# Start-up of the first feed-forward phase: the first weight strips and token columns fetched, split and consumed in pieces, with evacuation and gain transposes moved

A Trainium2 kernel in raw Bass, reviewed for correctness before it was run.

## The reference

~~~python
import jax, jax.numpy as jnp
from jax import lax
import numpy as np
D_MODEL = 1024
BATCH = 1
SEQ = 512
DEPTH = 2
N_META = 16
BLOCK_Q = 128
N_HEADS_SB = 8
N_HEADS_FOX = 8
HEAD_DIM = D_MODEL // (N_HEADS_SB + N_HEADS_FOX)
D_SB = N_HEADS_SB * HEAD_DIM
D_FOX = N_HEADS_FOX * HEAD_DIM
D_IN_ATTN = 3 * D_SB + 3 * D_FOX + N_HEADS_FOX
D_FF = 2816
POOL_WINDOWS = (2, 4, 8, 16)
N_POOL_GROUPS = len(POOL_WINDOWS)
POOL_GROUP = D_MODEL // N_POOL_GROUPS
RMS_EPS = 1e-6
N_EVEN = (DEPTH + 1) // 2
N_ODD = DEPTH // 2
kernel_name = "hybrid_stickbreak_fox_pool_macaron"
def rms_norm(x, g):
    xf = x.astype(jnp.float32)
    y = xf * lax.rsqrt(jnp.mean(xf * xf, axis=-1, keepdims=True) + RMS_EPS)
    return (y * g.astype(jnp.float32)).astype(x.dtype)
def swiglu(h, w_in, w_out):
    u = h @ w_in
    gate, up = u[..., :D_FF], u[..., D_FF:]
    return (jax.nn.silu(gate) * up) @ w_out
def attn_mixer(h, w_in, b_f, w_out):
    B, L, _ = h.shape
    proj = h @ w_in
    offs = np.cumsum([0, D_SB, D_SB, D_SB, D_FOX, D_FOX, D_FOX])
    def heads(i, n):
        t = proj[..., offs[i]:offs[i + 1]]
        return t.reshape(B, L, n, HEAD_DIM).transpose(0, 2, 1, 3)
    qa, ka, va = heads(0, N_HEADS_SB), heads(1, N_HEADS_SB), heads(2, N_HEADS_SB)
    qb, kb, vb = heads(3, N_HEADS_FOX), heads(4, N_HEADS_FOX), heads(5, N_HEADS_FOX)
    f_logit = proj[..., offs[6]:]
    log_f = jax.nn.log_sigmoid(f_logit.astype(jnp.float32) + b_f.astype(jnp.float32))
    c = jnp.cumsum(log_f, axis=1).transpose(0, 2, 1)
    scale = HEAD_DIM ** -0.5
    starts = [0] + list(range(N_META, L, BLOCK_Q))
    ends = starts[1:] + [L]
    out_sb, out_fox = [], []
    for q0, q1 in zip(starts, ends):
        tpos = jnp.arange(q0, q1)[:, None]
        spos = jnp.arange(q1)[None, :]
        strict = spos < tpos
        causal = spos <= tpos
        z = jnp.einsum('bhqd,bhkd->bhqk', qa[:, :, q0:q1], ka[:, :, :q1]).astype(jnp.float32) * scale
        log_not = jnp.where(strict, jax.nn.log_sigmoid(-z), 0.0)
        rest = lax.cumsum(log_not, axis=3, reverse=True) - log_not
        a_w = jnp.where(strict, jnp.exp(jax.nn.log_sigmoid(z) + rest), 0.0)
        out_sb.append(jnp.einsum('bhqk,bhkd->bhqd', a_w.astype(va.dtype), va[:, :, :q1]))
        s = jnp.einsum('bhqd,bhkd->bhqk', qb[:, :, q0:q1], kb[:, :, :q1]).astype(jnp.float32) * scale
        s = s + c[:, :, q0:q1, None] - c[:, :, None, :q1]
        p = jax.nn.softmax(jnp.where(causal, s, -jnp.inf), axis=-1)
        out_fox.append(jnp.einsum('bhqk,bhkd->bhqd', p.astype(vb.dtype), vb[:, :, :q1]))
    o_sb = jnp.concatenate(out_sb, axis=2).transpose(0, 2, 1, 3).reshape(B, L, D_SB)
    o_fox = jnp.concatenate(out_fox, axis=2).transpose(0, 2, 1, 3).reshape(B, L, D_FOX)
    return jnp.concatenate([o_sb, o_fox], axis=-1) @ w_out
def pool_mixer(h, w_pool, scale):
    B, L, _ = h.shape
    hf = h.astype(jnp.float32).reshape(B, L, N_POOL_GROUPS, POOL_GROUP)
    cs0 = jnp.concatenate([jnp.zeros((B, 1, N_POOL_GROUPS, POOL_GROUP), jnp.float32),
                           jnp.cumsum(hf, axis=1)], axis=1)
    t = jnp.arange(L)
    pooled = []
    for g, w in enumerate(POOL_WINDOWS):
        cg = cs0[:, :, g]
        upper = cg[:, 1:]
        lower = jnp.concatenate([jnp.zeros((B, w - 1, POOL_GROUP), jnp.float32),
                                 cg[:, :L - w + 1]], axis=1)
        cnt = jnp.minimum(t + 1, w).astype(jnp.float32)[None, :, None]
        pooled.append((upper - lower) / cnt - hf[:, :, g])
    p = jnp.stack(pooled, axis=2).astype(h.dtype)
    y = jnp.einsum('blgc,gcd->blgd', p, w_pool).reshape(B, L, D_MODEL)
    return y * scale
def setup_inputs(seed: int = 0) -> dict:
    key = jax.random.key(seed)
    ks = jax.random.split(key, 20)
    f32 = jnp.float32
    nrm = lambda k, shp, s: jax.random.normal(k, shp, f32) * s
    return {
        "x": nrm(ks[0], (BATCH, SEQ, D_MODEL), 1.0),
        "meta_tokens": nrm(ks[1], (N_META, D_MODEL), 1.0),
        "g_ffn1": 1.0 + nrm(ks[2], (DEPTH, D_MODEL), 0.02),
        "w_ffn1_in": nrm(ks[3], (DEPTH, D_MODEL, 2 * D_FF), D_MODEL ** -0.5),
        "w_ffn1_out": nrm(ks[4], (DEPTH, D_FF, D_MODEL), D_FF ** -0.5),
        "g_mix": 1.0 + nrm(ks[5], (DEPTH, D_MODEL), 0.02),
        "g_ffn2": 1.0 + nrm(ks[6], (DEPTH, D_MODEL), 0.02),
        "w_ffn2_in": nrm(ks[7], (DEPTH, D_MODEL, 2 * D_FF), D_MODEL ** -0.5),
        "w_ffn2_out": nrm(ks[8], (DEPTH, D_FF, D_MODEL), D_FF ** -0.5),
        "w_attn_in": nrm(ks[9], (N_EVEN, D_MODEL, D_IN_ATTN), D_MODEL ** -0.5),
        "b_forget": 2.0 + nrm(ks[10], (N_EVEN, N_HEADS_FOX), 0.1),
        "w_attn_out": nrm(ks[11], (N_EVEN, D_SB + D_FOX, D_MODEL), (D_SB + D_FOX) ** -0.5),
        "w_pool": nrm(ks[12], (N_ODD, N_POOL_GROUPS, POOL_GROUP, POOL_GROUP), POOL_GROUP ** -0.5),
        "pool_scale": 1.0 + nrm(ks[13], (N_ODD, D_MODEL), 0.02),
        "g_final": 1.0 + nrm(ks[14], (D_MODEL,), 0.02),
    }
def reference(x, meta_tokens, g_ffn1, w_ffn1_in, w_ffn1_out, g_mix, g_ffn2,
              w_ffn2_in, w_ffn2_out, w_attn_in, b_forget, w_attn_out,
              w_pool, pool_scale, g_final):
    B = x.shape[0]
    meta = jnp.broadcast_to(meta_tokens[None].astype(x.dtype), (B, N_META, D_MODEL))
    h = jnp.concatenate([meta, x], axis=1)
    for layer in range(DEPTH):
        h = h + 0.5 * swiglu(rms_norm(h, g_ffn1[layer]), w_ffn1_in[layer], w_ffn1_out[layer])
        u = rms_norm(h, g_mix[layer])
        i = layer // 2
        if layer % 2 == 0:
            h = h + attn_mixer(u, w_attn_in[i], b_forget[i], w_attn_out[i])
        else:
            h = h + pool_mixer(u, w_pool[i], pool_scale[i])
        h = h + 0.5 * swiglu(rms_norm(h, g_ffn2[layer]), w_ffn2_in[layer], w_ffn2_out[layer])
    return rms_norm(h, g_final)[:, N_META:]
_drawn_inputs = setup_inputs
def setup_inputs(seed=0):
    import zlib
    import numpy as np
    out = dict(_drawn_inputs(seed))
    spreads = {}
    factors = {'g_ffn1': 4.646,
     'g_mix': 3.177,
     'g_ffn2': 5.957,
     'b_forget': 49.592,
     'pool_scale': 18.685,
     'g_final': 8.22}
    for name, (base, spread) in spreads.items():
        noise = np.random.default_rng([zlib.crc32(name.encode()), seed]).standard_normal(out[name].shape)
        drawn = base * np.exp(spread * noise) if base else spread * noise
        out[name] = __import__('jax').numpy.asarray(drawn.astype(out[name].dtype))
    for name, factor in factors.items():
        out[name] = (out[name] * factor).astype(out[name].dtype)
    return out
~~~

## The kernel before

This version passed the check below.

Parts that the change does not touch are left out, as marked.

~~~python
import concourse.bass as bass
from concourse import mybir
from contextlib import ExitStack
import numpy as np
F32 = mybir.dt.float32
F32R = mybir.dt.float32r
ACT = mybir.ActivationFunctionType
ALU = mybir.AluOpType
AXX = mybir.AxisListType.X
P = 128
D = 1024
DK = D // P
META = 16
SEQ = 512
T = META + SEQ
HALF = T // 2
FF = 2816
FT = FF // P
BLOCKS = [8, 8, 6]
PLAIN_LATE, PLAIN = 6, 4
OUT_BANK = [3, 0, 1, 2, 0, 1, 2, 3]
KH = DK // 2
HALF_K = KH * P
HD = 64
NH = 8
SCALE = HD ** -0.5
WINDOWS = (2, 4, 8, 16)
EPS = 1e-6
RING = 4
UNIT = 8 * P
AHEAD = 2
QT = 5
MASKED = -3.0e38
BAND = P + max(WINDOWS) - 1
STEPS = 8
# ... lines 36 to 80 left out
def trunk(nc, x, meta_tokens, g_ffn1, w_ffn1_in, w_ffn1_out, g_mix, g_ffn2, w_ffn2_in, w_ffn2_out,
          w_attn_in, b_forget, w_attn_out, w_pool, pool_scale, g_final, out):
    PHASES, UNITS = plan()
# ... lines 84 to 86 left out
    with ctx:
        def sb(name, shape, dt=F32, at=ctx):
            return at.enter_context(nc.sbuf_tensor(name, shape, dt))
        def sem(name):
            return ctx.enter_context(nc.semaphore(name))
# ... lines 92 to 171 left out
        c_dram = nc.dram_tensor("c_dram", [4, NH, T], F32).ap()
        qk_dram = nc.dram_tensor("qk_dram", [2, 16, P, T], F32).ap()
        B = ((b0_hi, b0_lo), (b1_hi, b1_lo))
        psum = [ctx.enter_context(nc.psum_tensor(f"pair{i}", [P, 2, 512], F32)) for i in range(4)]
        landed = [sem(f"landed{i}") for i in range(RING)]
        hi_ready = sem("hi_ready")
        lo_ready = sem("lo_ready")
        unit_done = sem("unit_done")
        drained = sem("drained")
        silu_ready = sem("silu_ready")
        hid_ready = sem("hid_ready")
        act_hi_ready = sem("act_hi_ready")
        act_ready = sem("act_ready")
        xg_hi_ready = sem("xg_hi_ready")
        xg_ready = sem("xg_ready")
        sq_ready = sem("sq_ready")
        sq_added = sem("sq_added")
        sums_done = sem("sums_done")
        root_ready = sem("root_ready")
        rinv_ready = sem("rinv_ready")
        x_landed = [sem(f"x_landed{i}") for i in range(4)]
        meta_landed = sem("meta_landed")
        meta_turned = sem("meta_turned")
        meta_drained = sem("meta_drained")
        first_landed = sem("first_landed")
        rows_landed = sem("rows_landed")
        consts = sem("consts")
        consts2 = sem("consts2")
        gains_t = sem("gains_t")
        gains_ready = sem("gains_ready")
        turned = sem("turned")
        x_drained = sem("x_drained")
        zeroed = sem("zeroed")
        y_turned = sem("y_turned")
        y_apart = sem("y_apart")
        y_first = sem("y_first")
        y_second = sem("y_second")
        y_stored = sem("y_stored")
        x_blocks = sem("x_blocks")
        b_hi = sem("b_hi")
# ... lines 212 to 240 left out
        FINAL_X = PHASES[-1].x0
# ... lines 242 to 286 left out
        FIRST_S = 384
        FIRST_T = 2 * P
# ... lines 289 to 312 left out
        OPERANDS = (B11, B21, B22)
        T_ORDER = (B22, B12, B11, B21)
# ... lines 315 to 317 left out
        TERMS = ((w_hi, 0), (w_hi, 1), (w_lo, 0))
        FFNS = [ph for ph in PHASES if ph.kind == "ffn"]
# ... lines 320 to 652 left out
        def attn_dve(dve, ph, split, tail, inverse, X, A):
            dve.wait_ge(wf_split, 1)
            nc.vector.tensor_tensor(wf_lo[:, :, :], wf_raw[:, :, :], wf_hi[:, :, :], ALU.subtract).then_inc(wf_split, 1)
            def qk_low(qi):
                dve.wait_ge(qk_high_done, qi + 1)
                nc.vector.tensor_tensor(qk_lo[qi % 2][:, :], qk_tmp[qi % 2][:, :], qk_hi[qi % 2][:, :],
                                        ALU.subtract).then_inc(qk_low_done, 1)
            for u in range(24):
                n, j, i = ph.n0 + u, u % RING, u // RING
# ... lines 662 to 683 left out
                elif u == 4:
                    dve.wait_ge(fg_act, 3)
                    dve.wait_ge(fg_step, 3)
                    nc.vector.scalar_tensor_tensor(fg, fg, 0.0, fg_abs, ALU.min, ALU.subtract).then_inc(fg_step, 1)
                    dve.wait_ge(fg_step, 4)
                    nc.vector.tensor_tensor_scan(fg_sum, fg_one, fg, 0.0, ALU.mult, ALU.add).then_inc(fg_step, 1)
                elif u == 8:
                    dve.wait_ge(c_high, 2)
                    nc.vector.tensor_tensor(c_parts[:, 1, :], fg_sum, c_parts[:, 0, :], ALU.subtract).then_inc(c_low, 1)
                    nc.vector.tensor_tensor(c_parts[:, 3, :], c_parts[:, 0, :], fg_sum, ALU.subtract).then_inc(c_low, 1)
            for r in range(0, QT, 2):
                v_turned_out(dve, r, nc.vector.tensor_copy)
            def dve_step(hp, g, first):
# ... lines 697 to 731 left out
                nc.vector.tensor_tensor(sp_lo[g % 2][:, 0:w], softplus[g % 2][:, 0:w], sp_hi[g % 2][:, 0:w],
                                        ALU.subtract).then_inc(sp_low, 1)
                dve.wait_ge(p_exp, c + 1)
                nc.vector.reciprocal(stats[:, g % 2, 2:3], stats[:, g % 2, 1:2]).then_inc(p_inv, 1)
# ... lines 736 to 747 left out
            def fox_turned(hp, g):
# ... lines 749 to 754 left out
                nc.vector.tensor_copy(turned_p[s][:, :, :],
                                      src[:, 0:(s + 2) * P].rearrange("p (b q) -> p b q", q=P)).then_inc(pt_out, 1)
            def o_lower(hp):
                for kind in range(2):
                    dve.wait_ge(o_hi, 3 * hp + kind + 1)
                    nc.vector.tensor_tensor(o_tile(X[1], hp, kind), o_main[:, kind, :], o_tile(X[0], hp, kind),
                                            ALU.subtract).then_inc(o_split, 1)
                dve.wait_ge(o_hi, 3 * hp + 3)
                nc.vector.tensor_tensor(o_firsts(X[1], hp), o_first, o_firsts(X[0], hp), ALU.subtract).then_inc(o_split, 1)
            def dve_drain():
                fox_turned(NH // 2 - 1, 7)
# ... lines 766 to 777 left out
                    nc.vector.tensor_tensor(hm, pair_of(j), hm, ALU.add).then_inc(drained, 1)
                    if j < 3:
                        split(n + AHEAD + 1, (j + AHEAD + 1) % RING)
                    dve.wait_ge(drained, n + 1)
                    tail(m, ph.x0 + m, ph.xg0 + m, A, ph.gain, 0)
        def wait_apart(eng, sem_, count):
            if not isinstance(count, int):
                count = eng.to_reg(count)
            eng.wait_ge(consts, 8)
            eng.wait_ge(sem_, count)
        def splits_of(first, j):
            return [[3, 4], [4], [], []][j] if first else [AHEAD]
        def qk_index(u):
            return u if u < 8 else u - 4 if 12 <= u < 20 else None
        def z_pair(a):
            return (a + 1) % 4
        @block.sync
        def _(sp):
            def fetch_x(c):
                cols = slice(c * 2 * P, (c + 1) * 2 * P)
                sp.dma_start(x_in[:, :, cols], x[0, :, cols].rearrange("(a p) d -> p a d", p=P)).then_inc(x_landed[c], 16)
            fetch_x(0)
            sp.dma_start(meta_in[:, :], meta_tokens).then_inc(meta_landed, 16)
            def strip(w, r0, nk, c0, width=P):
                return w[r0:r0 + nk * P, bass.ds(c0, width)].rearrange("(k p) c -> p k c", p=P)
            def dst(j, nk, width=P):
                return raw[j][:, 0:nk * width].rearrange("p (k c) -> p k c", c=width)
            def fetch_to(n, j, nk, src, width=P, free=None):
                if not isinstance(n, int) or n >= RING:
                    sp.wait_ge(lo_ready, n - RING + 1 if free is None else free)
                sp.dma_start(dst(j, nk, width), src).then_inc(landed[j], 16)
            for ph in PHASES:
                if ph.kind == "ffn":
                    wi, wo = w_in[ph.which][ph.layer], w_out[ph.which][ph.layer]
                    for n0, t0, f0, nf, plain, pairs in ph.blocks:
                        for u in range(2 * plain):
                            if n0 == 0 and u == 3:
                                for c in range(1, 4):
                                    fetch_x(c)
                            fetch_to(n0 + u, u % RING, DK, strip(wi, 0, DK, (f0 + u // 2) * P + (u % 2) * FF))
                        for p in pairs:
                            free = pairs[p.head - 2].n + 2 if p.head >= 2 else None
                            for r in range(2):
                                fetch_to(p.n + r, (p.n + r) % RING, DK, strip(wi, 0, DK, (f0 + p.f) * P + r * FF), P, free)
                        n1 = n0 + 2 * nf
                        for m in range(DK):
                            free = pairs[m // 2 - 2].n + 2 if m < RING else None
                            fetch_to(n1 + m, m % RING, nf, strip(wo, f0 * P, nf, m * P), P, free)
                elif ph.kind == "attn":
                    sp.dma_start(wf_raw[:, :, :], w_attn_in[0, :, 6 * SEQ:6 * SEQ + NH].rearrange("(k p) c -> p k c", p=P))\
                      .then_inc(fg_landed, 16)
                    sp.dma_start(bf_col[:, :], b_forget.rearrange("l h -> h l")).then_inc(fg_landed, 16)
                    for u in range(24):
                        fetch_to(ph.n0 + u, u % RING, DK, strip(w_attn_in[0], 0, DK, u * P))
                    for i in range(2):
                        for j in range(4):
                            fetch_to(ph.n0 + 24 + 4 * i + j, j, DK, strip(w_attn_out[0], 0, DK, (4 * i + j) * P))
                        if i == 0:
                            stage_heads(sp, ph)
                else:
                    for j in range(4):
                        fetch_to(ph.n0 + j, j, 2, w_pool[0, j].rearrange("(k p) c -> p k c", p=P), 2 * P)
            for t in range(SEQ // P):
                for half, done in ((0, y_first), (1, y_second)):
                    cols = slice(half * 512, (half + 1) * 512)
                    sp.wait_ge(done, t + 1)
                    sp.dma_start(out[0, t * P:(t + 1) * P, cols], y_out[:, t, cols]).then_inc(y_stored, 16)
            sp.wait_ge(y_stored, 32 * (SEQ // P))
        def land_wait(eng, n, j):
            eng.wait_ge(landed[j], (n - j) * (16 // RING) + 16)
        @block.scalar
        def _(act):
            act.dma_start(first_rows[:, :], g_ffn1.rearrange("l (m p) -> (l m) p", p=P)).then_inc(first_landed, 16)
            act.dma_start(gain_rows[0:16, :], g_mix.rearrange("l (m p) -> (l m) p", p=P)).then_inc(rows_landed, 16)
            act.dma_start(gain_rows[16:32, :], g_ffn2.rearrange("l (m p) -> (l m) p", p=P)).then_inc(rows_landed, 16)
            act.dma_start(gain_rows[32:40, :], g_final.rearrange("(m p) -> m p", p=P)).then_inc(rows_landed, 16)
            act.dma_start(gain_rows[40:48, :], pool_scale.rearrange("l (m p) -> (l m) p", p=P)).then_inc(rows_landed, 16)
            def split(n, j):
                if isinstance(n, int) and n >= UNITS:
                    return
                land_wait(act, n, j)
                if not isinstance(n, int) or n >= RING:
                    act.wait_ge(unit_done, n - RING + 1)
                nc.scalar.activation(w_hi[j][:, :], raw[j][:, :], ACT.Copy).then_inc(hi_ready, 1)
            def tail(m, x1, X, gain, lo):
                v = h[:, m, lo:T]
                if gain is not None:
                    nc.scalar.activation(X[0][:, m, lo:T], v, ACT.Copy,
                                         scale=gains[:, gain * DK + m:gain * DK + m + 1] if isinstance(m, int)
                                         else gains[:, bass.ds(m + gain * DK, 1)]).then_inc(xg_hi_ready, 1)
                elif lo:
                    nc.scalar.activation(y_gained[:, m * SEQ:(m + 1) * SEQ], v, ACT.Copy,
                                         scale=gains[:, G_FINAL * DK + m:G_FINAL * DK + m + 1]).then_inc(scaled, 1)
                wait_apart(act, sq_added, x1)
                nc.scalar.activation(sq[:, lo:T], v, ACT.Square).then_inc(sq_ready, 1)
            def root(s, last):
                act.wait_ge(sums_done, s + 1)
                lo = META if last else 0
                nc.scalar.activation(tok(sq[:, :], last), pair_of(3, last), ACT.Sqrt, scale=1.0 / D,
                                     bias=eps_col[:, 0:1]).then_inc(root_ready, 1)
            def copied(dst, src):
                return nc.scalar.activation(dst, src, ACT.Copy)
            def b_high(ph, fi):
# ... lines 881 to 890 left out
            def a_high(p):
                land_wait(act, p.n, p.n % RING)
                if p.head:
                    act.wait_ge(p2_done, p.s)
                else:
                    act.wait_ge(unit_done, last_in(p.n, 0) + 1)
                copied(w_hi[0][:, :], raw[p.n % RING]).then_inc(hi_ready, 1)
            def s23_high(p):
                if p.head:
# ... lines 900 to 902 left out
                act.wait_ge(s2_done, p.s + 1)
                copied(w_hi[1][:, :], S23).then_inc(s23_hi, 1)
            def s14_high(p, prev):
                act.wait_ge(s4_done, p.s + 1)
                if prev is None:
                    act.wait_ge(unit_done, last_in(p.n, 2) + 1)
                else:
                    act.wait_ge(p5_done, p.s)
                    act.wait_ge(unit_done, prev.n + 1)
                copied(w_hi[2][:, :], s14(p.q)).then_inc(s14_hi, 1)
            def a22_high(p, two_before):
                land_wait(act, p.n + 1, (p.n + 1) % RING)
                if two_before is not None:
                    act.wait_ge(unit_done, two_before.n + 2)
                elif p.head == 0:
                    act.wait_ge(unit_done, last_in(p.n, 3) + 1)
                copied(a22(w_hi, p.q), raw_pair(p.n)[:, 3, :]).then_inc(hi_ready, 1)
            def c12_silu(ph, p):
                act.wait_ge(unit_done, p.n + 1)
# ... lines 922 to 975 left out
            def u2_copy(ph, p):
                w = width(ph.last)
                act.wait_ge(p6_done, p.s + 1)
                copied(parts[:, U2[p.q], 0:w], psum[0][:, p.q, 0:w]).then_inc(u2_out, 1)
            def pair_act(ph, A, pairs, p, lo, plain):
                w = width(ph.last)
                prev = pairs[p.head - 1] if p.head else None
# ... lines 983 to 999 left out
                if prev is not None:
                    c12_silu(ph, prev)
                if nxt is not None:
                    s23_high(nxt)
                else:
                    act.wait_ge(p7_done, p.s + 1)
                    split(n1 + 1, 1)
                if prev is not None:
                    hid_high(A, prev, lo)
                act.wait_ge(c11_out, p.s + 1)
                nc.scalar.activation(silu[:, times(ph.last, 0)], gate[:, times(ph.last, 0)],
                                     ACT.Silu).then_inc(silu_first, 1)
                act.wait_ge(p5_done, p.s + 1)
                if prev is not None:
                    act.wait_ge(drained, prev.n + 1)
                copied(parts[:, U4_PART, 0:w], psum[0][:, p.q, 0:w]).then_inc(u4_out, 1)
            act.wait_ge(consts, 8)
            nc.scalar.preload_act_table_set("sqrt_and_others")
            split(0, 0)
            act.wait_ge(gains_ready, 1)
            act.wait_ge(meta_drained, 1)
            for m in range(DK):
                act.wait_ge(x_drained, m + 1)
                tail(m, m, B[0], G_FFN1[0], 0)
                if m == 0:
                    split(1, 1)
                    split(2, 2)
            for ph in PHASES:
                X, A = B[ph.swapped], B[not ph.swapped]
                lo = META if ph.last else 0
                if ph.kind == "ffn":
                    fi = FFNS.index(ph)
                    for b, (n0, t0, f0, nf, plain, pairs) in enumerate(ph.blocks):
                        if plain:
                            plain_act(ph, fi, X, A, n0, t0, 2 * plain, pairs[0], lo)
                        for p in pairs:
                            pair_act(ph, A, pairs, p, lo, plain)
                        last_p = pairs[-1]
                        c12_silu(ph, last_p)
                        hid_high(A, last_p, lo)
                        n1 = n0 + 2 * nf
                        final = b == len(ph.blocks) - 1
                        if final:
                            nc.scalar.preload_act_table_set("sqrt_and_others")
                            split(n1 + AHEAD, AHEAD)
# ... lines 1045 to 1082 left out
            act.wait_ge(y_turned, 4)
            nc.scalar.activation(y_out[:, 3, 0:512], psum[3][:, 1, :], ACT.Copy).then_inc(y_apart, 1)
            act.wait_ge(sums_done, len(PHASES) + 1)
            nc.scalar.activation(root_col[:, 0:4], psum[3][:, 1, 0:4], ACT.Sqrt, scale=1.0 / D,
                                 bias=eps_col[:, 0:1]).then_inc(root_ready, 1)
            act.wait_ge(rinv_ready, len(PHASES) + 1)
            for t in range(SEQ // P):
                src = psum[t][:, 1, :] if t < 3 else y_out[:, 3, 0:512]
                nc.scalar.activation(y_out[:, t, 0:512], src, ACT.Copy, scale=rinv_col[:, t:t + 1]).then_inc(y_first, 1)
        @block.vector
        def _(dve):
            def split(n, j):
                if isinstance(n, int) and n >= UNITS:
                    return
                dve.wait_ge(hi_ready, n + 1)
                nc.vector.tensor_tensor(w_lo[j][:, :], raw[j][:, :], w_hi[j][:, :], ALU.subtract).then_inc(lo_ready, 1)
            def tail_gained(m, xg1, X, gain, lo):
                if gain is not None:
                    dve.wait_ge(xg_hi_ready, xg1 + 1)
                    g = gains[:, gain * DK + m:gain * DK + m + 1] if isinstance(m, int) else gains[:, bass.ds(m + gain * DK, 1)]
                    nc.vector.scalar_tensor_tensor(X[1][:, m, lo:T], h[:, m, lo:T], g, X[0][:, m, lo:T],
                                                   ALU.mult, ALU.subtract).then_inc(xg_ready, 1)
            def tail_sum(x1, lo):
                dve.wait_ge(sq_ready, x1 + 1)
                dve.wait_ge(sq_added, x1)
# ... lines 1108 to 1128 left out
            def b_low(ph, fi):
                for i, blk in enumerate(OPERANDS):
                    dve.wait_ge(b_hi, 3 * fi + i + 1)
                    nc.vector.tensor_tensor(b_part(blocks_lo, i, ph.last), b_part(blocks_x, blk, ph.last),
                                            b_part(blocks_hi, i, ph.last), ALU.subtract).then_inc(b_lo, 1)
            def t_sum(ph, fi, i):
                def blk(b):
# ... lines 1136 to 1138 left out
                if i == 0:
                    nc.vector.tensor_tensor(blk(B11), blk(B11), blk(B12), ALU.subtract).then_inc(t_sums, 1)
                elif i == 1:
                    nc.vector.tensor_tensor(blk(B12), blk(B12), blk(B22), ALU.subtract).then_inc(t_sums, 1)
                elif i == 2:
                    nc.vector.scalar_tensor_tensor(blk(B22), blk(B11), -1.0, blk(B22), ALU.mult,
                                                   ALU.subtract).then_inc(t_sums, 1)
                else:
                    nc.vector.tensor_tensor(blk(B21), blk(B21), blk(B22), ALU.add).then_inc(t_sums, 1)
            def t_low(ph, fi, X, i):
                dve.wait_ge(t_hi, 4 * fi + i + 1)
                nc.vector.tensor_tensor(t_part(X, 1, i, ph.last), b_part(blocks_x, T_ORDER[i], ph.last),
                                        t_part(X, 0, i, ph.last), ALU.subtract).then_inc(t_lo, 1)
            def weight_sums_13(p):
                land_wait(dve, p.n, p.n % RING)
                land_wait(dve, p.n + 1, (p.n + 1) % RING)
                count_ge(dve, s23_lo, p.s)
                count_ge(dve, s14_lo, p.s - 1)
# ... lines 1157 to 1165 left out
            def a_low(p):
                dve.wait_ge(hi_ready, p.n + 1)
                nc.vector.tensor_tensor(w_lo[0][:, :], raw[p.n % RING], w_hi[0][:, :], ALU.subtract).then_inc(lo_ready, 1)
            def a22_low(p):
# ... lines 1170 to 1193 left out
            def hid_low(A, p, lo):
                dve.wait_ge(act_hi_ready, p.t + 1)
                nc.vector.tensor_tensor(A[1][:, p.f, lo:T], hid[:, lo:T], A[0][:, p.f, lo:T],
                                        ALU.subtract).then_inc(act_ready, 1)
            def gate_out(ph, n):
                dve.wait_ge(unit_done, n + 1)
# ... lines 1200 to 1210 left out
            def plain_low(A, f, t, lo):
                dve.wait_ge(act_hi_ready, t + 1)
                nc.vector.tensor_tensor(A[1][:, f, lo:T], hid[:, lo:T], A[0][:, f, lo:T], ALU.subtract).then_inc(act_ready, 1)
            def plain_dve(ph, fi, X, A, n0, t0, units, p, lo):
                split(n0 + 3, 3)
# ... lines 1216 to 1283 left out
                a22_low(p)
            def pair_dve(ph, fi, X, A, pairs, p, plain, lo):
                w = width(ph.last)
                prev = pairs[p.head - 1] if p.head else None
# ... lines 1288 to 1312 left out
                if nxt is not None:
                    s23_low(nxt)
                else:
                    split(n1 + 1, 1)
                if prev is not None:
                    hid_low(A, prev, lo)
                dve.wait_ge(p7_done, p.s + 1)
                dve.wait_ge(u4_out, p.s + 1)
                count_ge(dve, act_ready, p.t)
                nc.vector.tensor_tensor(hid[:, times(ph.last, 1)], psum[2][:, p.q, 0:w], parts[:, U4_PART, 0:w],
                                        ALU.subtract).then_inc(drained, 1)
            nc.vector.memset(sumsq[:, :], 0.0).then_inc(zeroed, 1)
            dve.wait_ge(zeroed, 1)
            dve.wait_ge(gains_t, 1)
            nc.vector.tensor_copy(gains[:, 0:2 * DK], psum[2][:, 0, 0:2 * DK]).then_inc(gains_ready, 1)
            dve.wait_ge(meta_turned, 1)
            nc.vector.tensor_copy(h[:, :, 0:META], psum[2][:, 1, 0:DK * META].rearrange("p (m t) -> p m t", m=DK))\
              .then_inc(meta_drained, 1)
            def evacuate_x(m):
                dve.wait_ge(turned, m + 1)
                nc.vector.tensor_copy(h[:, m, META:T], psum[3][:, m % 2, :]).then_inc(x_drained, 1)
            evacuate_x(0)
            dve.wait_ge(gains_ready, 1)
            dve.wait_ge(meta_drained, 1)
            split(0, 0)
            tail_gained(0, 0, B[0], G_FFN1[0], 0)
            split(1, 1)
            dve.wait_ge(gains_t, 2)
            nc.vector.tensor_copy(gains[:, 2 * DK:8 * DK], psum[2][:, 0, 2 * DK:8 * DK]).then_inc(gains_ready, 1)
            split(2, 2)
            evacuate_x(1)
            tail_sum(0, 0)
            for m in range(1, DK):
                dve.wait_ge(x_drained, m + 1)
                tail_gained(m, m, B[0], G_FFN1[0], 0)
                if m + 1 < DK:
                    evacuate_x(m + 1)
                tail_sum(m, 0)
            for ph in PHASES:
                X, A = B[ph.swapped], B[not ph.swapped]
                lo = META if ph.last else 0
                if ph.kind == "ffn":
                    fi = FFNS.index(ph)
                    for b, (n0, t0, f0, nf, plain, pairs) in enumerate(ph.blocks):
                        if plain:
                            plain_dve(ph, fi, X, A, n0, t0, 2 * plain, pairs[0], lo)
                        for p in pairs:
                            pair_dve(ph, fi, X, A, pairs, p, plain, lo)
                        last_p = pairs[-1]
                        c21_hid(ph, last_p, lo)
                        hid_low(A, last_p, lo)
                        n1 = n0 + 2 * nf
                        final = b == len(ph.blocks) - 1
                        if final:
                            split(n1 + AHEAD, AHEAD)
                        def add_out(m):
                            dve.wait_ge(unit_done, n1 + m + 1)
# ... lines 1370 to 1439 left out
        def _(pe):
            def product(n, j, nk, rhs, last, ready=None, ready0=0):
                pe.wait_ge(lo_ready, n + 1)
                if not isinstance(n, int) or n >= RING:
                    pe.wait_ge(drained, n - RING + 1)
# ... lines 1445 to 1455 left out
            def out_first(n, rhs):
                pe.wait_ge(lo_ready, n + 1)
                pe.wait_ge(drained, n - RING + 1)
                for k in (0, 1, 2, 4, 5, 6, 3, 7):
# ... lines 1460 to 1467 left out
                mm.then_inc(unit_done, 1)
            def out_steps(n1, m, k0, k1, nk, rhs, last, t0):
                slot, bank_of = m % RING, psum[OUT_BANK[m]]
                for k in range(k0, k1):
# ... lines 1472 to 1482 left out
            def last_plain(n, j, rhs, last):
                pe.wait_ge(lo_ready, n + 1)
                pe.wait_ge(drained, n - RING + 1)
                for k in range(DK):
# ... lines 1487 to 1514 left out
            def fourth_product(ph, fi, X, p):
                if p.head == 0:
                    pe.wait_ge(t_lo, 4 * fi + T4 + 1)
                pe.wait_ge(lo_ready, p.n + 2)
                pe.wait_ge(drained, p.n + 1)
                x = psum[2][:, p.q, 0:width(ph.last)]
                seventh(x, 3, p.q * HALF_K, t_operand(X, T4, ph.last), ph.last, False).then_inc(unit_done, 1)
            def pair_pe(ph, fi, X, pairs, p):
# ... lines 1523 to 1525 left out
                y, x, z = (psum[i][:, p.q, 0:w] for i in range(3))
                pe.wait_ge(lo_ready, p.n + 1)
                if two is not None:
                    pe.wait_ge(silu_ready, two.t + 1)
# ... lines 1530 to 1565 left out
            def pool_pe(ph, X):
# ... lines 1567 to 1576 left out
                for g in range(4):
                    pe.wait_ge(lo_ready, n0 + g + 1)
                    pe.wait_ge(xg_ready, xg_base(ph) - DK + 2 * g + 2)
                    for a in range(2):
# ... lines 1581 to 1616 left out
                            pe.wait_ge(z_second, QT)
                        c0 = max(t - META, 0)
                        b0 = META if a == 0 else 0
                        cols = min(BAND - b0, SEQ - c0)
                        mm = nc.tensor.matmul(psum[m // 2][:, m % 2, c0:c0 + cols], z_tok[0:kn, a, m * P:(m + 1) * P],
                                              b[0:kn, b0:b0 + cols], start=(a == 0), stop=True, skip_group_check=True)
                    mm.then_inc(pool_done, 1)
            def sums(s, x1, n, last):
                pe.wait_ge(sq_added, x1)
                if n > 0:
                    pe.wait_ge(drained, n)
                for bank, c0, cols, t0 in halves(last):
                    mm = nc.tensor.matmul(psum[3][:, bank, c0:c0 + cols], ones[:, :], sumsq[:, t0:t0 + cols],
                                          start=True, stop=True)
                mm.then_inc(sums_done, 1)
            pe.wait_ge(consts, 8)
            pe.wait_ge(consts2, 1)
            def turn_x(m):
                if m % 2 == 0:
                    pe.wait_ge(x_landed[m // 2], 16)
                if m >= 2:
                    pe.wait_ge(x_drained, m - 1)
                for a in range(SEQ // P):
                    mm = nc.tensor.transpose(psum[3][:, m % 2, a * P:(a + 1) * P], x_in[:, a, m * P:(m + 1) * P], ident[:, :])
                mm.then_inc(turned, 1)
            turn_x(0)
            pe.wait_ge(first_landed, 16)
            nc.tensor.transpose(psum[2][:, 0, 0:2 * DK], first_rows[:, :], ident[0:2 * DK, 0:2 * DK]).then_inc(gains_t, 1)
            pe.wait_ge(meta_landed, 16)
            for m in range(DK):
                mm = nc.tensor.transpose(psum[2][:, 1, m * META:(m + 1) * META], meta_in[:, m * P:(m + 1) * P],
                                         ident[0:META, 0:META])
            mm.then_inc(meta_turned, 1)
            turn_x(1)
            pe.wait_ge(rows_landed, 64)
            pe.wait_ge(gains_ready, 1)
            nc.tensor.transpose(psum[2][:, 0, 2 * DK:8 * DK], gain_rows[:, :], ident[0:6 * DK, 0:6 * DK]).then_inc(gains_t, 1)
            pe.wait_ge(gains_ready, 2)
            pe.wait_ge(meta_drained, 1)
            def first_three(ph, X):
                for j in range(3):
                    pe.wait_ge(lo_ready, ph.n0 + j + 1)
                    if ph.n0 > 0:
                        pe.wait_ge(drained, ph.n0 + j - RING + 1)
                for k in range(DK):
                    if not ph.late and k == 2:
                        sums(ph.s0, ph.x0, ph.n0, ph.last)
                    pe.wait_ge(xg_ready, xg_base(ph) - DK + k + 1)
                    if ph.n0 == 0 and k + 2 < DK:
                        turn_x(k + 2)
                    blk = slice(k * P, (k + 1) * P)
                    for j in range(3):
                        for w, v in ((w_hi, 0), (w_hi, 1), (w_lo, 0)):
                            for bank, c0, cols, t0 in halves(ph.last):
                                mm = nc.tensor.matmul(psum[j][:, bank, c0:c0 + cols], w[j][:, blk],
                                                      X[v][:, k, t0:t0 + cols],
                                                      start=(k == 0 and w is w_hi and v == 0),
                                                      stop=(k == DK - 1 and w is w_lo))
                        if k == DK - 1:
                            mm.then_inc(unit_done, 1)
                            if j == 0 and ph.late:
                                sums(ph.s0, ph.x0, ph.n0, ph.last)
            for ph in PHASES:
                X, A = B[ph.swapped], B[not ph.swapped]
                if ph.kind == "ffn":
                    fi = FFNS.index(ph)
                    for b, (n0, t0, f0, nf, plain, pairs) in enumerate(ph.blocks):
                        if plain:
                            first_three(ph, X)
                            pe.wait_ge(root_ready, ph.s0 + 1)
                            for u in range(3, 2 * plain - 1):
# ... lines 1688 to 1693 left out
                        n1 = n0 + 2 * nf
                        pe.wait_ge(lo_ready, n1 + 1)
                        pe.wait_ge(drained, last_in(n0, 3) + 1 if not plain and n0 > 0 else n0 + 2 * plain)
                        out_steps(n1, 0, 0, 2, nf, A, ph.last, t0)
                        third_product(ph, last_p)
                        fourth_product(ph, fi, X, last_p)
                        out_steps(n1, 0, 2, nf - 1, nf, A, ph.last, t0)
                        pe.wait_ge(lo_ready, n1 + 2)
                        pe.wait_ge(silu_ready, last_p.t + 1)
                        out_steps(n1, 1, 0, 2, nf, A, ph.last, t0)
                        out_steps(n1, 0, nf - 1, nf, nf, A, ph.last, t0)
                        for m in range(1, DK):
                            pe.wait_ge(lo_ready, n1 + m + 1)
                            if m == 2:
                                pe.wait_ge(c11_out, last_p.s + 1)
# ... lines 1709 to 1733 left out
        def _(pool):
            for t in (ident, neg_tri, causal):
                nc.gpsimd.memset(t[:, :], {id(ident): 0.0, id(neg_tri): -1.0, id(causal): 0.0}[id(t)]).then_inc(consts, 1)
            nc.gpsimd.memset(ones[:, :], 1.0).then_inc(consts, 1)
            nc.gpsimd.memset(neg_ones[:, :], -1.0).then_inc(consts, 1)
# ... lines 1739 to 1748 left out
            for ph in PHASES:
# ... lines 1750 to 1774 left out
                for i, s in enumerate((0, 3)):
                    pool.wait_ge(first_zero, 3 + i)
                    nc.gpsimd.memset(probs_pad(s), 0.0).then_inc(first_zero, 1)
                def mask(t, g, done):
                    _, q0, nq = stick_tile(g)
                    if g % 4 == 0:
# ... lines 1781 to 1785 left out
                    nc.gpsimd.affine_select(out=own, in_=own, compare_op=ALU.is_gt, fill=0.0, base=ahead,
                                            pattern=[[1, P - ahead]], channel_multiplier=-1).then_inc(done, 1)
                def weight_mask(hp, g):
                    wait_apart(pool, w_done, STEPS * hp + g + 1)
# ... lines 1790 to 1818 left out
_INS = ["x", "meta_tokens", "g_ffn1", "w_ffn1_in", "w_ffn1_out", "g_mix", "g_ffn2", "w_ffn2_in", "w_ffn2_out",
        "w_attn_in", "b_forget", "w_attn_out", "w_pool", "pool_scale", "g_final"]
def kernel(**inputs):
# ... lines 1822 to 1825 left out
    for name in _INS:
        a = np.ascontiguousarray(inputs[name])
        arrays[f"in_{name}"] = a
        args.append(nc.dram_tensor(f"in_{name}", a.shape, mybir.dt.from_np(a.dtype), kind="ExternalInput").ap())
    out = nc.dram_tensor("out_y", (1, SEQ, D), F32, kind="ExternalOutput").ap()
# ... lines 1831 to 1834 left out
~~~

## The change

The change shortens the start of the kernel by letting the first matmuls begin before three whole weight strips have landed. The first three strips arrive in pieces of two, two and four K-tiles, interleaved with the columns of `x`. ScalarE and VectorE split each piece into high and low parts, and TensorE waits only for the piece that the current `k` needs. Evacuation of the turned `x` tiles moves from VectorE to ScalarE for all but the first, `meta_in` moves to the scalar queue, and the second gain transpose moves into the `k` loop on a free PSUM bank.

~~~diff
--- before.py
+++ after.py
@@ -189,8 +189,14 @@
         sums_done = sem("sums_done")
         root_ready = sem("root_ready")
         rinv_ready = sem("rinv_ready")
         x_landed = [sem(f"x_landed{i}") for i in range(4)]
+        first_pieces = [sem(f"first_pieces{i}") for i in range(3)]
+        second_pieces = sem("second_pieces")
+        hi_first = sem("hi_first")
+        lo_first = sem("lo_first")
+        hi_second = sem("hi_second")
+        lo_second = sem("lo_second")
         meta_landed = sem("meta_landed")
         meta_turned = sem("meta_turned")
         meta_drained = sem("meta_drained")
         first_landed = sem("first_landed")
@@ -792,29 +798,39 @@
         def z_pair(a):
             return (a + 1) % 4
         @block.sync
         def _(sp):
-            def fetch_x(c):
-                cols = slice(c * 2 * P, (c + 1) * 2 * P)
+            def fetch_x(c, m0, m1):
+                cols = slice(m0 * P, m1 * P)
                 sp.dma_start(x_in[:, :, cols], x[0, :, cols].rearrange("(a p) d -> p a d", p=P)).then_inc(x_landed[c], 16)
-            fetch_x(0)
-            sp.dma_start(meta_in[:, :], meta_tokens).then_inc(meta_landed, 16)
             def strip(w, r0, nk, c0, width=P):
                 return w[r0:r0 + nk * P, bass.ds(c0, width)].rearrange("(k p) c -> p k c", p=P)
             def dst(j, nk, width=P):
                 return raw[j][:, 0:nk * width].rearrange("p (k c) -> p k c", c=width)
             def fetch_to(n, j, nk, src, width=P, free=None):
                 if not isinstance(n, int) or n >= RING:
                     sp.wait_ge(lo_ready, n - RING + 1 if free is None else free)
                 sp.dma_start(dst(j, nk, width), src).then_inc(landed[j], 16)
+            def fetch_piece(j, k0, k1, done):
+                src = strip(w_in[0][0], k0 * P, k1 - k0, (j // 2) * P + (j % 2) * FF)
+                at = raw[j][:, k0 * P:k1 * P].rearrange("p (k c) -> p k c", c=P)
+                sp.dma_start(at, src).then_inc(done, 16)
+            fetch_x(0, 0, 1)
+            for j in range(3):
+                fetch_piece(j, 0, 2, first_pieces[j])
+            fetch_x(0, 1, 2)
+            fetch_x(1, 2, 4)
+            for j in range(3):
+                fetch_piece(j, 2, 4, second_pieces)
+            fetch_x(2, 4, 6)
+            for j in range(3):
+                fetch_piece(j, 4, DK, landed[j])
+            fetch_x(3, 6, 8)
             for ph in PHASES:
                 if ph.kind == "ffn":
                     wi, wo = w_in[ph.which][ph.layer], w_out[ph.which][ph.layer]
                     for n0, t0, f0, nf, plain, pairs in ph.blocks:
-                        for u in range(2 * plain):
-                            if n0 == 0 and u == 3:
-                                for c in range(1, 4):
-                                    fetch_x(c)
+                        for u in range(3 if n0 == 0 else 0, 2 * plain):
                             fetch_to(n0 + u, u % RING, DK, strip(wi, 0, DK, (f0 + u // 2) * P + (u % 2) * FF))
                         for p in pairs:
                             free = pairs[p.head - 2].n + 2 if p.head >= 2 else None
                             for r in range(2):
@@ -847,8 +863,9 @@
             eng.wait_ge(landed[j], (n - j) * (16 // RING) + 16)
         @block.scalar
         def _(act):
             act.dma_start(first_rows[:, :], g_ffn1.rearrange("l (m p) -> (l m) p", p=P)).then_inc(first_landed, 16)
+            act.dma_start(meta_in[:, :], meta_tokens).then_inc(meta_landed, 16)
             act.dma_start(gain_rows[0:16, :], g_mix.rearrange("l (m p) -> (l m) p", p=P)).then_inc(rows_landed, 16)
             act.dma_start(gain_rows[16:32, :], g_ffn2.rearrange("l (m p) -> (l m) p", p=P)).then_inc(rows_landed, 16)
             act.dma_start(gain_rows[32:40, :], g_final.rearrange("(m p) -> m p", p=P)).then_inc(rows_landed, 16)
             act.dma_start(gain_rows[40:48, :], pool_scale.rearrange("l (m p) -> (l m) p", p=P)).then_inc(rows_landed, 16)
@@ -1014,17 +1031,30 @@
                     act.wait_ge(drained, prev.n + 1)
                 copied(parts[:, U4_PART, 0:w], psum[0][:, p.q, 0:w]).then_inc(u4_out, 1)
             act.wait_ge(consts, 8)
             nc.scalar.preload_act_table_set("sqrt_and_others")
-            split(0, 0)
+            def high_piece(j, k0, k1, done):
+                cols = slice(k0 * P, k1 * P)
+                nc.scalar.activation(w_hi[j][:, cols], raw[j][:, cols], ACT.Copy).then_inc(done, 1)
+            for j in range(3):
+                act.wait_ge(first_pieces[j], 16)
+                high_piece(j, 0, 2, hi_first)
             act.wait_ge(gains_ready, 1)
             act.wait_ge(meta_drained, 1)
             for m in range(DK):
+                if m:
+                    act.wait_ge(turned, m + 1)
+                    nc.scalar.activation(h[:, m, META:T], psum[3][:, m % 2, :], ACT.Copy).then_inc(x_drained, 1)
                 act.wait_ge(x_drained, m + 1)
                 tail(m, m, B[0], G_FFN1[0], 0)
-                if m == 0:
-                    split(1, 1)
-                    split(2, 2)
+                if m == 1:
+                    act.wait_ge(second_pieces, 48)
+                    for j in range(3):
+                        high_piece(j, 2, 4, hi_second)
+                elif m == 2:
+                    for j in range(3):
+                        land_wait(act, j, j)
+                        high_piece(j, 4, DK, hi_ready)
             for ph in PHASES:
                 X, A = B[ph.swapped], B[not ph.swapped]
                 lo = META if ph.last else 0
                 if ph.kind == "ffn":
@@ -1327,28 +1357,37 @@
             nc.vector.tensor_copy(gains[:, 0:2 * DK], psum[2][:, 0, 0:2 * DK]).then_inc(gains_ready, 1)
             dve.wait_ge(meta_turned, 1)
             nc.vector.tensor_copy(h[:, :, 0:META], psum[2][:, 1, 0:DK * META].rearrange("p (m t) -> p m t", m=DK))\
               .then_inc(meta_drained, 1)
-            def evacuate_x(m):
-                dve.wait_ge(turned, m + 1)
-                nc.vector.tensor_copy(h[:, m, META:T], psum[3][:, m % 2, :]).then_inc(x_drained, 1)
-            evacuate_x(0)
+            def low_piece(j, k0, k1, done):
+                cols = slice(k0 * P, k1 * P)
+                nc.vector.tensor_tensor(w_lo[j][:, cols], raw[j][:, cols], w_hi[j][:, cols], ALU.subtract).then_inc(done, 1)
+            dve.wait_ge(turned, 1)
+            nc.vector.tensor_copy(h[:, 0, META:T], psum[3][:, 0, :]).then_inc(x_drained, 1)
             dve.wait_ge(gains_ready, 1)
             dve.wait_ge(meta_drained, 1)
-            split(0, 0)
-            tail_gained(0, 0, B[0], G_FFN1[0], 0)
-            split(1, 1)
-            dve.wait_ge(gains_t, 2)
-            nc.vector.tensor_copy(gains[:, 2 * DK:8 * DK], psum[2][:, 0, 2 * DK:8 * DK]).then_inc(gains_ready, 1)
-            split(2, 2)
-            evacuate_x(1)
-            tail_sum(0, 0)
-            for m in range(1, DK):
+            for m in range(DK):
                 dve.wait_ge(x_drained, m + 1)
+                if m == 0:
+                    dve.wait_ge(hi_first, 1)
+                    low_piece(0, 0, 2, lo_first)
+                elif m == DK - 1:
+                    dve.wait_ge(gains_t, 2)
+                    nc.vector.tensor_copy(gains[:, 2 * DK:8 * DK], psum[3][:, 0, 2 * DK:8 * DK]).then_inc(gains_ready, 1)
                 tail_gained(m, m, B[0], G_FFN1[0], 0)
-                if m + 1 < DK:
-                    evacuate_x(m + 1)
+                if m == 0:
+                    for j in range(1, 3):
+                        dve.wait_ge(hi_first, j + 1)
+                        low_piece(j, 0, 2, lo_first)
                 tail_sum(m, 0)
+                if m == 1:
+                    for j in range(3):
+                        dve.wait_ge(hi_second, j + 1)
+                        low_piece(j, 2, 4, lo_second)
+                elif m == 2:
+                    for j in range(3):
+                        dve.wait_ge(hi_ready, j + 1)
+                        low_piece(j, 4, DK, lo_ready)
             for ph in PHASES:
                 X, A = B[ph.swapped], B[not ph.swapped]
                 lo = META if ph.last else 0
                 if ph.kind == "ffn":
@@ -1631,9 +1670,11 @@
                 mm.then_inc(sums_done, 1)
             pe.wait_ge(consts, 8)
             pe.wait_ge(consts2, 1)
             def turn_x(m):
-                if m % 2 == 0:
+                if m < 2:
+                    pe.wait_ge(x_landed[0], 16 * (m + 1))
+                elif m % 2 == 0:
                     pe.wait_ge(x_landed[m // 2], 16)
                 if m >= 2:
                     pe.wait_ge(x_drained, m - 1)
                 for a in range(SEQ // P):
@@ -1646,27 +1687,37 @@
             for m in range(DK):
                 mm = nc.tensor.transpose(psum[2][:, 1, m * META:(m + 1) * META], meta_in[:, m * P:(m + 1) * P],
                                          ident[0:META, 0:META])
             mm.then_inc(meta_turned, 1)
-            turn_x(1)
-            pe.wait_ge(rows_landed, 64)
             pe.wait_ge(gains_ready, 1)
-            nc.tensor.transpose(psum[2][:, 0, 2 * DK:8 * DK], gain_rows[:, :], ident[0:6 * DK, 0:6 * DK]).then_inc(gains_t, 1)
-            pe.wait_ge(gains_ready, 2)
             pe.wait_ge(meta_drained, 1)
             def first_three(ph, X):
-                for j in range(3):
-                    pe.wait_ge(lo_ready, ph.n0 + j + 1)
-                    if ph.n0 > 0:
+                if ph.n0 > 0:
+                    for j in range(3):
+                        pe.wait_ge(lo_ready, ph.n0 + j + 1)
                         pe.wait_ge(drained, ph.n0 + j - RING + 1)
                 for k in range(DK):
                     if not ph.late and k == 2:
                         sums(ph.s0, ph.x0, ph.n0, ph.last)
                     pe.wait_ge(xg_ready, xg_base(ph) - DK + k + 1)
-                    if ph.n0 == 0 and k + 2 < DK:
+                    if ph.n0 == 0 and 0 < k < DK - 2:
                         turn_x(k + 2)
+                    if ph.n0 == 0 and k == DK - 2:
+                        pe.wait_ge(rows_landed, 64)
+                        pe.wait_ge(x_drained, DK - 1)
+                        nc.tensor.transpose(psum[3][:, 0, 2 * DK:8 * DK], gain_rows[:, :], ident[0:6 * DK, 0:6 * DK])\
+                          .then_inc(gains_t, 1)
                     blk = slice(k * P, (k + 1) * P)
                     for j in range(3):
+                        if ph.n0 == 0:
+                            if k == 0:
+                                pe.wait_ge(lo_first, j + 1)
+                                if j:
+                                    turn_x(j)
+                            elif k == 2:
+                                pe.wait_ge(lo_second, j + 1)
+                            elif k == 4:
+                                pe.wait_ge(lo_ready, j + 1)
                         for w, v in ((w_hi, 0), (w_hi, 1), (w_lo, 0)):
                             for bank, c0, cols, t0 in halves(ph.last):
                                 mm = nc.tensor.matmul(psum[j][:, bank, c0:c0 + cols], w[j][:, blk],
                                                       X[v][:, k, t0:t0 + cols],
~~~

## The check

The check is the build for the chip, then a run in the instruction-level simulator with its race detector on. The run must end, and the outputs must be finite and agree with the reference within bounds. The ways it can end:

A. it passes
B. a data race: two accesses to the same memory (SBUF, PSUM or DRAM) that nothing orders, a PSUM bank conflict among them
C. a semaphore race: a wait that different increments can meet, or an increment or clear that is not ordered with a wait and can change what the wait sees
D. deadlock or hang: instructions wait on each other for ever, whether the build finds the cycle, the simulator stops, or the run times out
E. NaN or inf turns up in an output or on the way
F. wrong values: finite, but they differ from the reference by more than the check allows
G. a read of memory that was never written or still holds another tile's data, or an access out of bounds
H. the build refuses the kernel: no space, an operand or instruction that the hardware rules do not allow, or a check of the builder such as low-precision accumulation
I. the chip stops the program with an error

## The review, before the run

**`x_landed[0]`, least trusted.** `fetch_x(0, 0, 1)` and `fetch_x(0, 1, 2)` both end in `.then_inc(x_landed[c], 16)` with `c == 0`. The sync queue has no wait between them, only three `fetch_piece` calls, so both transfers can be in flight together.

TensorE does `pe.wait_ge(x_landed[0], 16 * (m + 1))`, so `turn_x(0)` passes at 16. The final count is 32, and nothing says which transfer supplies the first 16. The Trainium skill, "DMA: Bandwidth & Descriptors", says that up to 16 engines each post their own increment, that completion is not FIFO per issuing engine, and that each transfer in flight needs its own semaphore. Ten increments from the first transfer and six from the second satisfy the wait while part of columns 0:128 is missing.

The wait for 32 in `turn_x(1)` is sound. Before, this semaphore had one transfer and a wait of 16. Every other shared DMA count visible here is awaited in full (`rows_landed` 64, `second_pieces` 48), has its own semaphore (`first_pieces[j]`), or is ordered by a ring wait (`landed[j]`).

**Other counts.**
- `hi_first`, `lo_first`, `hi_second` and `lo_second` each get three increments, with waits of `j + 1`. Safe.
- `hi_ready` and `lo_ready` still stand at 3 after start-up, so `split(n0 + 3, 3)` waiting for 4 is unchanged.
- `landed[j]` gets one transfer for n = j. The next use of the slot waits for 32. Safe.
- `x_drained`: VectorE makes increment 1, ScalarE 2 to 8. ScalarE waits for 1 before making its own, so the order is fixed.

**Deadlock.** `turn_x(1)` needs `lo_first` 2. That needs `tail_gained(0)`, which needs ScalarE's `tail(0)` and `x_drained` 1; none of these needs turn 1. Turn 2 needs `lo_first` 3. From k = 1 to 5, turn k+2 needs `xg_ready` k+1 and `x_drained` k+1, both produced from earlier turns. `gains_t` 2 is issued at k = 6 after `x_drained` 7, and VectorE awaits it at m = 7 before the `xg_ready` 8 that k = 7 needs. `sums` needs `sq_added` 8, reached afterwards. No cycle found.

**PSUM.** `turn_x(m)` writes bank m % 2 of `psum[3]` after `x_drained` m-1, which covers tile m-2. The gain transpose writes bank 0 after `x_drained` 7, so tile 6 is out; tile 7 is in bank 1. `sums` overwrites bank 0 after `sq_added` 8, behind the gains copy in VectorE's stream. `psum[2]` is protected by `gains_ready` 1 and `meta_drained` 1. Accumulation groups live in `psum[0..2]`, away from the transposes.

**Reliance on engine order.** No wait for `gains_ready` 2 remains in the visible code. Readers of `gains[:, 16:64]` are ordered through a later VectorE increment such as `xg_ready` 8. Likewise, reuse of `raw[0]` waits only for `lo_ready`, while the earlier pieces were read by earlier VectorE instructions. Both hold if completion on VectorE is in order, as its strict FIFO queue suggests. This is a smaller doubt.

**Shapes and coverage.** Pieces 0:2, 2:4 and 4:8 cover all eight K-tiles, and the waits at k = 0, 2 and 4 match. Turns 0 to 7 each occur once. Columns 16:64 match 48 gain rows. `range(3 if n0 == 0 else 0, 2 * plain)` skips exactly the units fetched in pieces. `h` is written whole, with meta columns first and tile columns before each `tail`.

**Numerics.** An fp32 Copy on ScalarE replaces a VectorE copy, and the split arithmetic is the same. No new range issue.

The ordering on `x_landed[0]` is the one suspicion that no line closes. If the detector treats two transfers of one queue as FIFO, the version passes.

Chances: A 0.30, B 0.07, C 0.57, D 0.02, E 0.005, F 0.01, G 0.01, H 0.01, I 0.005.

Forecast: C

## The result

The version failed with a semaphore race.

~~~text
SemaphoreRace: PE (I-8528) waits for semaphore $119 x_landed0 >= 16, which can be met by SP (I-52) (incremented it to 16) and also by SP (I-56) (incremented it to 32): on hardware the wait may pass after either.
~~~

## The repair

A later version passed the same check. Against the failing version:

~~~diff
--- before.py
+++ after.py
@@ -183,19 +183,19 @@
         act_hi_ready = sem("act_hi_ready")
         act_ready = sem("act_ready")
         xg_hi_ready = sem("xg_hi_ready")
         xg_ready = sem("xg_ready")
         sq_ready = sem("sq_ready")
         sq_added = sem("sq_added")
         sums_done = sem("sums_done")
         root_ready = sem("root_ready")
         rinv_ready = sem("rinv_ready")
-        x_landed = [sem(f"x_landed{i}") for i in range(4)]
+        x_landed = [sem(f"x_landed{i}") for i in range(5)]
         first_pieces = [sem(f"first_pieces{i}") for i in range(3)]
         second_pieces = sem("second_pieces")
         hi_first = sem("hi_first")
         lo_first = sem("lo_first")
         hi_second = sem("hi_second")
         lo_second = sem("lo_second")
         meta_landed = sem("meta_landed")
         meta_turned = sem("meta_turned")
         meta_drained = sem("meta_drained")
@@ -811,26 +811,26 @@
                     sp.wait_ge(lo_ready, n - RING + 1 if free is None else free)
                 sp.dma_start(dst(j, nk, width), src).then_inc(landed[j], 16)
             def fetch_piece(j, k0, k1, done):
                 src = strip(w_in[0][0], k0 * P, k1 - k0, (j // 2) * P + (j % 2) * FF)
                 at = raw[j][:, k0 * P:k1 * P].rearrange("p (k c) -> p k c", c=P)
                 sp.dma_start(at, src).then_inc(done, 16)
             fetch_x(0, 0, 1)
             for j in range(3):
                 fetch_piece(j, 0, 2, first_pieces[j])
-            fetch_x(0, 1, 2)
-            fetch_x(1, 2, 4)
+            fetch_x(1, 1, 2)
+            fetch_x(2, 2, 4)
             for j in range(3):
                 fetch_piece(j, 2, 4, second_pieces)
-            fetch_x(2, 4, 6)
+            fetch_x(3, 4, 6)
             for j in range(3):
                 fetch_piece(j, 4, DK, landed[j])
-            fetch_x(3, 6, 8)
+            fetch_x(4, 6, 8)
             for ph in PHASES:
                 if ph.kind == "ffn":
                     wi, wo = w_in[ph.which][ph.layer], w_out[ph.which][ph.layer]
                     for n0, t0, f0, nf, plain, pairs in ph.blocks:
                         for u in range(3 if n0 == 0 else 0, 2 * plain):
                             fetch_to(n0 + u, u % RING, DK, strip(wi, 0, DK, (f0 + u // 2) * P + (u % 2) * FF))
                         for p in pairs:
                             free = pairs[p.head - 2].n + 2 if p.head >= 2 else None
                             for r in range(2):
@@ -1666,21 +1666,21 @@
                     pe.wait_ge(drained, n)
                 for bank, c0, cols, t0 in halves(last):
                     mm = nc.tensor.matmul(psum[3][:, bank, c0:c0 + cols], ones[:, :], sumsq[:, t0:t0 + cols],
                                           start=True, stop=True)
                 mm.then_inc(sums_done, 1)
             pe.wait_ge(consts, 8)
             pe.wait_ge(consts2, 1)
             def turn_x(m):
                 if m < 2:
-                    pe.wait_ge(x_landed[0], 16 * (m + 1))
+                    pe.wait_ge(x_landed[m], 16)
                 elif m % 2 == 0:
-                    pe.wait_ge(x_landed[m // 2], 16)
+                    pe.wait_ge(x_landed[m // 2 + 1], 16)
                 if m >= 2:
                     pe.wait_ge(x_drained, m - 1)
                 for a in range(SEQ // P):
                     mm = nc.tensor.transpose(psum[3][:, m % 2, a * P:(a + 1) * P], x_in[:, a, m * P:(m + 1) * P], ident[:, :])
                 mm.then_inc(turned, 1)
             turn_x(0)
             pe.wait_ge(first_landed, 16)
             nc.tensor.transpose(psum[2][:, 0, 0:2 * DK], first_rows[:, :], ident[0:2 * DK, 0:2 * DK]).then_inc(gains_t, 1)
             pe.wait_ge(meta_landed, 16)
~~~

## Which parts matter

Each of these was run through the same check:

- only the part of the repair at lines 192 to 192 (from `x_landed = [sem(f"x_landed{i}") for i in range(4)]`) of the failing version: failed with a semaphore race, as before
- only the part of the repair at lines 820 to 827 (from `fetch_x(0, 1, 2)`) of the failing version: was refused by the build ("IndexError: list index out of range /   line 1882, in kernel: trunk(nc, *args, out) /   line 800, in trunk: @block.sync")
- only the part of the repair at lines 1675 to 1677 (from `pe.wait_ge(x_landed[0], 16 * (m + 1))`) of the failing version: was refused by the build ("IndexError: list index out of range /   line 1478, in trunk: @block.tensor /   line 1736, in _: first_three(ph, X)")
- the repair without its part at lines 192 to 192 (from `x_landed = [sem(f"x_landed{i}") for i in range(4)]`) of the failing version: was refused by the build ("IndexError: list index out of range /   line 1882, in kernel: trunk(nc, *args, out) /   line 800, in trunk: @block.sync")
- the repair without its part at lines 820 to 827 (from `fetch_x(0, 1, 2)`) of the failing version: failed with a semaphore race, as before
- the repair without its part at lines 1675 to 1677 (from `pe.wait_ge(x_landed[0], 16 * (m + 1))`) of the failing version: deadlocked ("DeadlockException: Deadlock detected! / simulate(): machine quiescent with 37 timeline(s) still parked — deadlock: /   core 0 I-22566: parked on SemWait { wait: SyncWait { sync_type: semaphore, id: 107, ant_name: Some("drained"), wait_mode: sem_ge_imm, wait_value: Some(69), wait_reg: None }, receive_overhead_ns: 35 }")

## Why

The change splits the fetch of the first two 128-column tiles of `x` into two transfers but keeps one semaphore for both. `fetch_x(0, 0, 1)` and `fetch_x(0, 1, 2)` each end in `.then_inc(x_landed[c], 16)` with `c == 0`. Between them the sync queue issues three `fetch_piece` calls and contains no wait. Nothing orders the second transfer's increments after the completion of the first.

The count of `x_landed[0]` therefore runs from 0 to 32. TensorE waits on it twice through `pe.wait_ge(x_landed[0], 16 * (m + 1))`: for 16 in `turn_x(0)` and for 32 in `turn_x(1)`. The wait for 32 is the full total and needs both transfers. The wait for 16 is the one in the message.

The message names I-52, which took the semaphore to 16, and I-56, which took it to 32. Their numbers differ by four, which fits the two `fetch_x` calls with three piece fetches between them. The simulated run happened to count them in order. The checker objects that either transfer may supply what the wait for 16 needs, while `turn_x(0)` reads only columns 0:128, the first transfer's data.

The repair gives each token transfer its own semaphore. There are five semaphores, the transfers use indices 0 to 4 once each, and every wait is for 16. A wait for 16 can then be met only by the transfer that carries the columns read. This cures the ordering; it does not merely quiet the checker.

All three parts are needed together, as the partial runs show:

- Line 192 alone only adds an unused fifth semaphore, and the race stays.
- The fetches at 820 to 827 alone index `x_landed[4]` in a list of four, hence the IndexError. The waits alone fail the same way, since `m // 2 + 1` is 4 for m = 6.
- Without the fetch part, both transfers still raise `x_landed[0]`, and the race stays although the list and the waits are new.
- Without the wait part, the run deadlocks. `x_landed[0]` is raised once, to 16, by `fetch_x(0, 0, 1)`. TensorE passes `turn_x(0)` and later reaches `turn_x(1)` at k = 0, which still waits for 32. No later line raises that semaphore, so by the count TensorE stops there. The printed excerpt shows another parked instruction, one waiting for `drained` to reach 69; it does not show the `x_landed` wait itself.

Moving the later transfers from indices 1, 2, 3 to 2, 3, 4 is renumbering. Keeping them and giving columns 128:256 the new index 4, with `turn_x(1)` waiting on it, would separate the transfers equally well (not run).

The rest of the change is untouched by the repair and passes: the pieces, the moved evacuation, the gain transpose in the `k` loop and `meta_in` on the scalar queue. That includes `second_pieces`, which three transfers share and which is awaited only at its total of 48.

The evidence does not settle how often the wait would pass early on hardware.

## On a chip

Yes, it could do silent harm: the transposes of `turn_x(0)` could read parts of `x_in` that have not landed, and wrong values would flow into the first tile of `h`. This rests on the Trainium skill, "DMA: Bandwidth & Descriptors", which reports stale reads on trn2 when two transfers in flight shared a semaphore and early increments of the later one filled the earlier one's count; this kernel was not run on a chip in anything shown.

## The review in hindsight

The review named the fault and the letter. The deciding step was to set the two producers of `x_landed[0]` beside the wait: "The final count is 32, and nothing says which transfer supplies the first 16." It also separated the sound wait for 32 from the unsound wait for 16, and the message names only the latter.

Its example of ten increments from one transfer and six from the other is a possible mixture, given that each DMA engine posts its own increment. It left open whether the detector treats two transfers of one queue as FIFO and kept 0.30 for a pass on that ground. The run shows that the detector does not.

The places it closed, such as `landed[j]`, `second_pieces`, the `psum[3]` banks and the turn order, stand unchanged in the version that passed.

## What to carry to other kernels

When one DMA is split into pieces, list for each semaphore every transfer that raises it and every value awaited. A wait below the total is a race if another transfer on the same semaphore, one that the wait does not count on, can be in flight before the transfers it counts on have landed, even when both were issued from one queue. Give each piece that is awaited separately its own semaphore, or share one and wait only for the full total, as `second_pieces` at 48 does here. Change the semaphores, the transfers and the waits together: in the runs above every incomplete repair raced, failed to build or deadlocked.
